# A change to a kernel

A Trainium2 kernel in raw Bass. Each change is traced through the code before it is run; then its result is given, and at the end why.

## The inputs

From the reference program:

~~~python
D_MODEL = 2048
BATCH = 1
SEQ = 256
DEPTH = 2
CHUNK = 64
Q_BLOCK = 128
FOX_HEAD_DIM = 128
FOX_HEADS = D_MODEL // (2 * FOX_HEAD_DIM)
FOX_WIDTH = FOX_HEADS * FOX_HEAD_DIM
CONV_CHANNELS = D_MODEL - FOX_WIDTH
CONV_WIDTH = 31
IN0_WIDTH = 3 * FOX_WIDTH + FOX_HEADS + 2 * CONV_CHANNELS
GDN_HEAD_DIM = 128
GDN_QK_HEADS = D_MODEL // GDN_HEAD_DIM
GDN_V_HEADS = 2 * GDN_QK_HEADS
GDN_QK_WIDTH = GDN_QK_HEADS * GDN_HEAD_DIM
GDN_V_WIDTH = GDN_V_HEADS * GDN_HEAD_DIM
GDN_QKV_WIDTH = 2 * GDN_QK_WIDTH + GDN_V_WIDTH
SHORT_CONV = 4
IN1_WIDTH = GDN_QKV_WIDTH + GDN_V_WIDTH + 2 * GDN_V_HEADS
D_FF = -(-8 * D_MODEL // (3 * 256)) * 256
N_EVEN = (DEPTH + 1) // 2
N_ODD = DEPTH // 2
NORM_EPS = 1e-6
kernel_name = "hybrid_fox_conformer_gdn_trunk"
~~~

The reference program's inputs, by name, type and shape:

~~~text
x: float32 [1, 256, 2048]
norm_mix0: float32 [1, 2048]
w_in0: float32 [1, 2048, 5128]
fgate_bias0: float32 [1, 8]
conv_w0: float32 [1, 31, 1024]
conv_b0: float32 [1, 1024]
conv_ln_g0: float32 [1, 1024]
conv_ln_b0: float32 [1, 1024]
w_out0: float32 [1, 2048, 2048]
norm_mix1: float32 [1, 2048]
w_in1: float32 [1, 2048, 12352]
short_conv1: float32 [1, 4, 8192]
a_log1: float32 [1, 32]
dt_bias1: float32 [1, 32]
o_norm1: float32 [1, 128]
w_out1: float32 [1, 4096, 2048]
norm_ffn: float32 [2, 2048]
w_gate: float32 [2, 2048, 5632]
w_up: float32 [2, 2048, 5632]
w_down: float32 [2, 5632, 2048]
final_norm: float32 [2048]
~~~

## The kernel

This version passes the check below. Parts that the changes do not touch are left out, as marked.

~~~python
import math
from contextlib import ExitStack
import concourse.bass as bass
from concourse import mybir
F32 = mybir.dt.float32
F32R = mybir.dt.float32r
BF16 = mybir.dt.bfloat16
ALU = mybir.AluOpType
ACT = mybir.ActivationFunctionType
AX = mybir.AxisListType
P = 128
T = 256
TT = T // P
D = 2048
KT = D // P
GW = 512
GM = GW // P
NCH = 4
# ... lines 19 to 21 left out
HEADS0 = 8
CONV_W = 31
CT = 8
F_COL = 3 * 1024
GLU_COL = F_COL + HEADS0
QK_HEADS = 16
V_HEADS = 32
# ... lines 29 to 33 left out
G_MIX0, G_MIX1, G_FFN0, G_FFN1, G_FINAL = 0, 16, 32, 48, 64
CB, LG, LB, ON, NVEC = 80, 88, 96, 104, 105
NORM_COL = (G_MIX0, G_FFN0, G_MIX1, G_FFN1, G_FINAL)
class Group:
    def __init__(self, w, col, rhs, kind, kc=4, row=0, step=0, at=0, norm=None, k0=0):
        self.w, self.col, self.rhs, self.kind = w, col, rhs, kind
        self.kc, self.row, self.step, self.at, self.norm, self.k0 = kc, row, step, at, norm, k0
class Segment:
    def __init__(self, name, n, groups, deltanet=False, unrolled=False):
        self.name, self.n, self.groups, self.unrolled = name, n, groups, unrolled
# ... lines 44 to 51 left out
        self.G = s.first + len(s.groups) * i + b
# ... lines 53 to 100 left out
    at = resid = pair = scaled = conv = silu = summed = 0
    for n, s in enumerate(segs):
        s.first, s.scaled, s.conv, s.silu = at, scaled, conv, silu
# ... lines 104 to 110 left out
        s.resid, s.pair = resid, pair
# ... lines 112 to 115 left out
def trunk(nc, x, norm_mix0, w_in0, fgate_bias0, conv_w0, conv_b0, conv_ln_g0, conv_ln_b0, w_out0,
# ... lines 117 to 129 left out
    with ctx:
# ... lines 131 to 135 left out
        def sb(name, shape, dt=F32, at=None):
            size = 2 if dt == BF16 else 4
            for s in shape[1:]:
                size *= s
            if at is None:
                at = region((size + 31) // 32 * 32)
            return nc.alloc_sbuf_tensor_at(name, shape, dt, offset=base + at)
# ... lines 143 to 148 left out
        h_at = region(2 * KT * 2 * T * 4)
        hs = [sb(f"hs{p}", [P, KT, 2, T], F32R, at=h_at + p * 32768) for p in range(2)]
        r_at = region(KT * T * 4)
        xT = sb("xT", [P, KT, T], at=r_at)
        xn_at = region(8192)
        xn = sb("xn", [P, 2, 4, T], at=xn_at)
# ... lines 155 to 158 left out
        sq_acc = sb("sq_acc", [P, T])
# ... lines 160 to 162 left out
        ident = sb("ident", [P, P])
        ones = sb("ones", [P, P])
        triu = sb("triu", [P, P])
        gate_cb = sb("gate_cb", [P, TT, V_HEADS])
        vec = sb("vec", [P, NVEC])
        cw_at = region(1024)
        conv_w = sb("conv_w", [P, CONV_W, CT], at=cw_at)
        short_w = sb("short_w", [P, 4, 64])
        bias = sb("bias", [P, 72])
# ... lines 172 to 175 left out
        h1 = h_at + 32768
# ... lines 177 to 183 left out
        rsum = sb("rsum", [P, 2, TT], at=h1 + 25760)
        rinv = sb("rinv", [P, 2, TT], at=h1 + 25792)
        sp = [sb(f"sp{n}", [P, 64], at=h1 + 28672 + 256 * n) for n in range(8)]
        u_pad = sb("u_pad", [P, CT, CONV_W - 1 + T], at=h_at + 16384)
        u_sq = sb("u_sq", [P, CT, T], at=x_at)
        prod = sb("prod", [P, 2, CT - CONV_DVE, T], at=ut_at)
        conv = sb("conv", [P, CT, T], at=xn_at)
# ... lines 191 to 197 stand in the diff
        wsm = sb("wsm", [P, KT, 64], at=h1 + 16384)
        wsm_s = sb("wsm_s", [P, KT, P], F32R, at=h1 + 20480)
        nar = sb("nar", [P, GW], at=h1 + 30720)
        qk_in = sb("qk_in", [P, 2, SQ, T], at=h_at)
        ys = sb("ys", [P, SQ, T], at=h_at + 4096)
        vs = sb("vs", [P, SV, T], at=h_at + 8192)
        vb = sb("vb", [P, SV, TT, P], at=h_at + 8192)
# ... lines 205 to 214 left out
        I = sb("I", [P, SV, 3, P], at=h_at + 53248)
# ... lines 216 to 229 left out
        ctx.enter_context(nc.sbuf_tensor("arena", [P, top[0] // 4], F32))
        acc = ctx.enter_context(nc.psum_tensor("acc", [P, GM, GW], F32))
        aux = [ctx.enter_context(nc.psum_tensor(f"aux{n}", [P, 512], F32)) for n in range(4)]
        def sem(name):
            return ctx.enter_context(nc.semaphore(name))
# ... lines 235 to 242 stand in the diff
        xn_ready, xsh_ready, xs_ready = sem("xn_ready"), sem("xsh_ready"), sem("xs_ready")
        gate_silu, h_prod, h_hi, h_ready = sem("gate_silu"), sem("h_prod"), sem("h_hi"), sem("h_ready")
        nar_mm, nar_cp = sem("nar_mm"), sem("nar_cp")
        wsm_in, wsm_hi, wsm_lo, wsm_mm = [sem(f"wsm_in{n}") for n in range(2)], sem("wsm_hi"), sem("wsm_lo"), sem("wsm_mm")
        sp_dve, sp_act = sem("sp_dve"), sem("sp_act")
        fox_pe0, fox_cp = sem("fox_pe0"), sem("fox_cp")
        glu_sig, glu_made, conv_step = sem("glu_sig"), sem("glu_made"), sem("conv_step")
        conv_start, conv_act, conv_added = sem("conv_start"), sem("conv_act"), sem("conv_added")
        ln_pe, ln_dve, ln_act = sem("ln_pe"), sem("ln_dve"), sem("ln_act")
        fx_scores, fx_turned, fx_out = sem("fx_scores"), sem("fx_turned"), sem("fx_out")
        fx_biased, fx_masked, fx_max, fx_exp = sem("fx_biased"), sem("fx_masked"), sem("fx_max"), sem("fx_exp")
        fx_recip, fx_normed, fx_copied = sem("fx_recip"), sem("fx_normed"), sem("fx_copied")
        fx_hi, fx_lo, ln_hi, ln_lo = sem("fx_hi"), sem("fx_lo"), sem("ln_hi"), sem("ln_lo")
        gg_pe, gg_dve, gg_act = sem("gg_pe"), sem("gg_dve"), sem("gg_act")
        sc_step, conv_silu = sem("sc_step"), sem("conv_silu")
        l2_act, l2_pe, l2_dve = sem("l2_act"), sem("l2_pe"), sem("l2_dve")
        gd_pe = [sem(f"gd_pe{a}") for a in range(SQ)]
        gd_dve = [sem(f"gd_dve{a}") for a in range(SQ)]
        gd_act = [sem(f"gd_act{a}") for a in range(SQ)]
        gd_pool, inv_dve, rms_o = sem("gd_pool"), sem("inv_dve"), sem("rms_o")
        rows_out, l_rows, i_rows = sem("rows_out"), sem("l_rows"), sem("i_rows")
        ld_out, ld_in, xd_out, xd_in = sem("ld_out"), sem("ld_in"), sem("xd_out"), sem("xd_in")
        pool_mark, act_mark = sem("pool_mark"), sem("act_mark")
        fg_tmp, fox_lf = sem("fg_tmp"), sem("fox_lf")
        og_saved, og_back, scaled = sem("og_saved"), sem("og_back"), sem("scaled")
# ... lines 268 to 274 stand in the diff
            return {"x": xs, "h0": hs[0], "h1": hs[1]}[g.rhs][:, g.k0:]
        def walk(eng, visit, peel_first=True):
            before = None
            for s in segs:
                last = len(s.groups) - 1
# ... lines 280 to 303 left out
        def apart(pool):
            pool.sem_inc(pool_mark, 1)
# ... lines 306 to 324 left out
        def y_bank(g, t):
            return aux[2 * g + t][:] if g < 2 else acc[:, 2 * g - 4 + t, :]
# ... lines 327 to 353 stand in the diff
                sp_e.dma_start(out[0, t * P:(t + 1) * P, :], stage[:, t]).then_inc(out_sent, 16)
            sp_e.wait_ge(out_sent, 16 * TT)
        def pool_program(pool):
            steps = [0]
            def link(ins):
                steps[0] += 1
                ins.then_inc(const_step, 1)
                pool.wait_ge(const_step, steps[0])
            def select(m, pattern, base_, mult, fill=0.0, op=ALU.is_ge):
                link(pool.affine_select(out=m, in_=m, compare_op=op, fill=fill, base=base_,
                                        pattern=pattern, channel_multiplier=mult))
            link(pool.memset(ident[:], 0.0))
            select(ident[:], [[-1, P]], 0, 1, fill=1.0, op=ALU.not_equal)
            link(pool.memset(ones[:], 1.0))
            link(pool.memset(triu[:], 1.0))
            select(triu[:], [[1, P]], 0, -1)
            for n, v in enumerate((EPS, P * EPS, TINY)):
# ... lines 371 to 376 stand in the diff
            def post(here):
                s, i, g, G = here.s, here.i, here.g, here.G
                if g.kind == "resid":
                    R = resid_no(here)
                    for m in range(GM):
# ... lines 382 to 384 left out
                        nc.gpsimd.tensor_tensor(row, row, ut[:, m], ALU.add).then_inc(resid_added, 1)
                    if g.norm is not None:
                        for m in range(GM):
                            n = 16 * g.norm + 4 * i + m
                            pool.wait_ge(resid_added, 4 * R + m + 1)
                            pool.wait_ge(sq_added, n)
                            apart(pool)
                            row = resid_row(here, m)
                            nc.gpsimd.tensor_tensor(sq_one[:], row, row, ALU.mult).then_inc(sq_made, 1)
                            pool.wait_ge(sq_made, n - 15)
                            nc.gpsimd.tensor_tensor(sq_acc[:], sq_acc[:], sq_one[:], ALU.add).then_inc(sq_added, 1)
                if g.kind == "glu_gate":
                    pool.wait_ge(glu_sig, i + 1)
                    nc.gpsimd.tensor_tensor(u_pad[:, 4 * i:4 * i + 4, CONV_W - 1:], gt[:], ut[:],
                                            ALU.mult).then_inc(glu_made, 1)
                if g.kind == "up":
# ... lines 401 to 403 left out
                    nc.gpsimd.tensor_tensor(ut[:], gt[:], ut[:], ALU.mult).then_inc(h_prod, 1)
# ... lines 405 to 414 left out
            def visit(here, before, kc):
# ... lines 416 to 420 left out
                if here.starts and g.kind == "resid" and g.norm is not None:
                    pool.wait_ge(ss_ready, g.norm)
                    pool.memset(sq_acc[:], 0.0).then_inc(sq_zeroed, 1)
                    pool.wait_ge(sq_zeroed, g.norm)
                if s.name == "down2" and s.resid < 16 and here.starts:
                    pool.wait_ge(acc_ready, 4 * s.first)
                    pool.dma_start(wsm[:], w_in1[0, :, BA_COL:BA_COL + 64]
                                   .rearrange("(k p) n -> p k n", p=P)).then_inc(wsm_in[1], 16)
# ... lines 429 to 454 left out
        def scalar_program(act):
            def split_hi(G, c, kc, h):
                if kc == 1 and h == 1:
                    return
                act.wait_ge(raw_in[c], 16 * G + 16)
                if not (isinstance(G, int) and G == 0 and c < 2):
                    if c == 1:
                        act.wait_ge(acc_ready, 4 * G)
                    else:
                        act.wait_ge(w_used, 3 * G + (c - 1 if c else 0))
                k = slice(0, min(2, kc)) if h == 0 else slice(2, kc)
                nc.scalar.activation(w_hi[:, c % 2, k], raw[:, c, k], ACT.Copy).then_inc(hi_ready, 2 if kc == 1 else 1)
            def sums(G, m):
# ... lines 468 to 470 left out
                nc.scalar.activation(tmp[:, m % 2], acc[:, m, T:2 * T], ACT.Copy).then_inc(tmp_ready, 1)
# ... lines 472 to 487 left out
            def gains(here):
                g, i = here.g, here.i
                if g.kind == "resid" and g.norm in (1, 2, 3):
                    n = 4 * g.norm + i
                    act.wait_ge(xn_ready, n + 1)
                    act_apart(act)
                    nc.scalar.activation(xs[:, bass.ds(4 * i, 4), 0, :], xn[:, 0], ACT.Copy).then_inc(xsh_ready, 1)
            def og_upper(c0, count, src):
                for c in range(c0, c0 + count):
                    k = 4 * (c % 4)
# ... lines 498 to 541 stand in the diff
                if s.name == "qkv" and i == 1 and b == 0:
                    steps[0] = fox_act(act)
                ahead = s.name == "out0b" and here.starts
# ... lines 545 to 560 left out
                for c in range(NCH):
                    def split(h):
                        if ahead and c == 0:
                            return
                        if c < NCH - 1:
# ... lines 566 to 575 stand in the diff
                        act.wait_ge(og_back, 32)
                        og_upper(2, 2, qk_old)
                    if s.name == "in1_last" and b == 5 and c in (1, 2):
                        act.wait_ge(og_old_in, 16)
                        act.wait_ge(og_ready, 4)
                        all_heads(act, gd_pe, NP * (SETS - 1) + (P_Z6 if c == 1 else P_O))
                        og_upper(3 + c, 1, og_old)
                    if c == 0 and before is not None:
# ... lines 584 to 601 stand in the diff
                    if s.name == "qkv" and c < NCH - 1:
                        conv_taps_act(act, *ADDS(12 * i + 4 * b + c))
                    if c < NCH - 1:
# ... lines 605 to 615 left out
            nc.scalar.activation(rms_c[:], acc[:, 3, 0:TT], ACT.Sqrt, bias=eps[:, 0:1], scale=1.0 / D).then_inc(y_rms, 1)
# ... lines 617 to 633 left out
        def silu_act(act, here):
# ... lines 635 to 652 left out
            src = gt if here.b in here.s.conv_of else ut
            nc.scalar.activation(dst, src[:], ACT.Silu).then_inc(conv_silu, 1)
        def norm_act(act, n):
            act.wait_ge(ss_ready, n + 1)
            nc.scalar.activation(rms[:], aux[0][:, 0:T], ACT.Sqrt, bias=eps[:, 0:1], scale=1.0 / D).then_inc(rms_ready, 1)
            nc.scalar.activation(rms_c[:], aux[0][:, T:T + TT], ACT.Sqrt, bias=eps[:, 0:1], scale=1.0 / D)\
                .then_inc(rms_ready, 1)
# ... lines 660 to 666 stand in the diff
                if (n, c) == (1, 1):
                    softplus_act(act, 0)
# ... lines 669 to 679 left out
        def small_act(act, which, n):
            act.wait_ge(wsm_in[which], 16)
            nc.scalar.activation(wsm_s[:, :, 0:n], wsm[:, :, 0:n], ACT.Copy).then_inc(wsm_hi, 1)
        def narrow_copy(act, which, n):
            act.wait_ge(nar_mm, which + 1)
            nc.scalar.activation(nar[0:2 * n], aux[2][0:2 * n, :], ACT.Copy).then_inc(nar_cp, 1)
# ... lines 686 to 690 left out
        def fox_gate_act(act):
            act.wait_ge(fox_pe0, 1)
            nc.scalar.activation(ncT[:], aux[1][0:HEADS0, 0:T], ACT.Copy, scale=-math.sqrt(P)).then_inc(fox_cp, 1)
            nc.scalar.activation(cq[:].rearrange("p t h -> p (t h)"), aux[2][:, 0:16], ACT.Copy).then_inc(fox_cp, 1)
        def fox_act(act):
# ... lines 696 to 703 left out
            def turned(n):
                for p in range(2):
                    act.wait_ge(fx_turned, 2 * n + p + 1)
                    nc.scalar.activation(pT[:, p], aux[2 * p + 1][:, 0:384], ACT.Copy).then_inc(fx_copied, 1)
            def high(n):
                for p in range(2):
                    act.wait_ge(fx_out, 2 * n + p + 1)
                    nc.scalar.activation(hs[0][:, 2 * n + p, 0, :], aux[2 * p + 1][:, 0:T], ACT.Copy).then_inc(fx_hi, 1)
            def ln_high(half):
                cs = slice(4 * half, 4 * half + 4)
                for c in range(4 * half, 4 * half + 4):
                    last = nc.scalar.activation(u_sq[:, c], conv[:, c], ACT.Silu, scale=vec[:, LG + c:LG + c + 1],
                                                bias=vec[:, LB + c:LB + c + 1])
                last.then_inc(ln_act, 1)
                act.wait_ge(ln_act, 4 + half)
                nc.scalar.activation(hs[0][:, 8 + 4 * half:12 + 4 * half, 0, :], u_sq[:, cs], ACT.Copy).then_inc(ln_hi, 1)
# ... lines 720 to 746 left out
            for t in range(TT):
                last = nc.scalar.activation(rms[:, t * P:(t + 1) * P], aux[2 * t][:, 384:512], ACT.Sqrt,
                                            bias=eps[:, 0:1], scale=1.0 / 1024)
# ... lines 750 to 858 left out
        def vector_program(dve):
# ... lines 860 to 871 left out
            def room(here, before):
# ... lines 873 to 889 left out
                elif kind.startswith("gdn"):
                    dve.wait_ge(resid_added, 4 * s.resid)
# ... lines 892 to 898 left out
            def gain_split(n, i):
                for k in range(4):
                    kt = 4 * i + k
# ... lines 902 to 904 left out
                last.then_inc(xn_ready, 1)
# ... lines 906 to 909 left out
            def post(here):
# ... lines 911 to 913 left out
                if g.kind == "resid":
                    if g.norm in (1, 2, 3):
                        dve.wait_ge(resid_added, 4 * resid_no(here) + 4)
                        dve.wait_ge(xs_ready, 4 * g.norm + here.i)
# ... lines 918 to 948 left out
            def long_conv(s, i, b, c):
                n = 4 * b + c
                if s.name == "glu" and i == 1:
                    conv_taps_dve(dve, *TAPS(n - 8))
                if s.name == "qkv":
                    n += 12 * i
                    conv_taps_dve(dve, *TAPS(n))
                    if n == 0:
# ... lines 957 to 978 stand in the diff
                if s.name == "qkv" and i == 1 and b == 0:
                    steps[0] = fox_dve(dve)
# ... lines 981 to 994 left out
                for c in range(NCH):
                    def split(h):
                        if ahead and c == 0:
                            return
                        if c < NCH - 1:
                            split_lo(G, c + 1, g.kc, h)
# ... lines 1001 to 1006 stand in the diff
                    if c < NCH - 1 or not on:
                        split(1)
                    if s.name == "in1_last" and b == 2 and c == 1:
# ... lines 1010 to 1029 stand in the diff
                    if c < NCH - 1:
                        long_conv(s, i, b, c)
                        tick(steps, WOVEN(s, i, c, 1))
                    if c < NCH - 1:
# ... lines 1034 to 1060 left out
            for m in range(GM):
                row = xT[:, 4 * i + m]
                dve.wait_ge(acc_free, 4 * here.G + m + 1)
                nc.vector.tensor_tensor(row, row, ut[:, m], ALU.add).then_inc(resid_added, 1)
            dve.wait_ge(resid_added, 4 * R + 4)
            last_rows = xT[:, 4 * i:4 * i + 4]
            nc.vector.tensor_tensor(gt[:], last_rows, last_rows, ALU.mult).then_inc(y_sq, 1)
# ... lines 1068 to 1078 left out
        def first_lower(dve, c):
            dve.wait_ge(xsh_ready, c + 1)
            nc.vector.tensor_tensor(xs[:, 4 * c:4 * c + 4, 1, :], xn[:, c % 2],
                                    xs[:, 4 * c:4 * c + 4, 0, :].bitcast(F32), ALU.subtract).then_inc(xs_ready, 1)
        def norm_dve(dve, n):
            dve.wait_ge(rms_ready, 2 * n + 2)
            nc.vector.reciprocal(rstd[:], rms[:]).then_inc(rstd_ready, 1)
            nc.vector.reciprocal(rstd_c[:], rms_c[:]).then_inc(rstd_ready, 1)
            dve.wait_ge(rstd_ready, 2 * n + 2)
# ... lines 1088 to 1094 stand in the diff
                    fox_gate_dve(dve)
            if here.s.name == "in1_first":
                if (n, c) == (0, 0):
# ... lines 1098 to 1112 left out
        def fox_gate_dve(dve):
# ... lines 1114 to 1128 left out
            nc.vector.tensor_tensor(s0, ps[:, :, 0], s0, ALU.add).then_inc(fg_tmp, 1)
            dve.wait_ge(fg_tmp, 1)
            nc.vector.tensor_tensor(s0, s0, rstd_c[:].unsqueeze(2).to_broadcast([P, TT, HEADS0]), ALU.mult).then_inc(fg_tmp, 1)
            dve.wait_ge(fg_tmp, 2)
            nc.vector.tensor_tensor(s0, s0, fb, ALU.add).then_inc(fg_tmp, 1)
# ... lines 1134 to 1136 left out
            nc.vector.tensor_scalar(logf[:], w2(ln), -1.0, None, ALU.mult).then_inc(fox_lf, 1)
# ... lines 1138 to 1150 left out
        def gates_dve1(dve):
            z, az, e, u, ln, d, m, r = (t[:] for t in sp)
            ps = aux[3][:, 0:256].rearrange("p (t two n) -> p t two n", t=TT, two=2)
            nc.vector.tensor_tensor(small[:], ps[:, :, 0], small[:], ALU.add).then_inc(fg_tmp, 1)
# ... lines 1155 to 1218 left out
        def fox_dve(dve):
# ... lines 1220 to 1246 left out
            def low(n):
# ... lines 1248 to 1304 left out
        def gdn_dve(dve, j):
# ... lines 1306 to 1345 left out
            for a in range(SQ):
# ... lines 1347 to 1349 left out
                for r in range(2):
                    low, high = slice(64 * r, 64 * r + 32), slice(64 * r + 32, 64 * r + 64)
# ... lines 1352 to 1355 left out
                for r in range(2):
                    low, high = slice(64 * r, 64 * r + 32), slice(64 * r + 32, 64 * r + 64)
# ... lines 1358 to 1383 left out
        def invert(dve, j):
# ... lines 1385 to 1407 left out
            def rows(m):
                return m.unsqueeze(2).to_broadcast([P, 8, 8, 8])
            def cols(m):
# ... lines 1411 to 1476 left out
        def rows_load(pool, j, src, dst, landed):
            n = SV * 3 * P
            pool.dma_start(dst[:].rearrange("p h n c -> p (h n c)"),
                           g_rows[src:src + 1, bass.ds(n * j, n)].to_broadcast([P, n])).then_inc(landed, 16)
        def gdn_pool(pool, j):
# ... lines 1482 to 1508 left out
            for half in range(2):
                pool.dma_start(Lb[64 * half:64 * half + 64, 0:1024], l_diag).then_inc(ld_in, 16)
# ... lines 1511 to 1540 left out
        def fox_pool(pool):
            for h in range(HEADS0):
                pool.wait_ge(fx_biased, h + 1)
                w = sc[:, h % 2].rearrange("p t (x c) -> p (t x) c", c=P)[:, 0:4:3, :]
                pool.affine_select(out=w, in_=w, compare_op=ALU.is_ge, fill=NEG, base=0,
# ... lines 1546 to 1573 stand in the diff
                for t in range(TT):
                    last = mm(aux[0][:, T + t:T + t + 1], sq_acc[:, t * P:(t + 1) * P], ones[:, 0:1], start=True, stop=True)
                last.then_inc(ss_ready, 1)
# ... lines 1577 to 1583 left out
            def narrow_turn(which, n):
                pe.wait_ge(nar_cp, which + 1)
                for t in range(TT):
                    o = aux[3][:, 2 * n * t:2 * n * (t + 1)]
                    mm(o, nar[0:2 * n, t * P:(t + 1) * P], ident[0:2 * n, 0:2 * n], start=True, stop=False,
                       skip_group_check=True)
                    last = mm(o[:, 0:n], nar[0:n, T + t * P:T + (t + 1) * P], ident[0:n, 0:n], start=False, stop=True,
# ... lines 1591 to 1597 stand in the diff
                for low, tokens in V_QUARTER if c < NCH - 1 else V_LAST:
                    if low:
                        pe.wait_ge(lo_ready, 8 * G + 2 * c + 2)
                    w = w_lo if low else w_hi
                    for t, k, h in ((t, k, h) for t in tokens for k in range(4) for h in range(1 if low else 2)):
# ... lines 1603 to 1612 left out
            def visit(here, before, kc_):
# ... lines 1614 to 1621 left out
                for c in range(NCH):
# ... lines 1623 to 1626 left out
                    if s.name in NORMED and here.starts:
                        pe.wait_ge(xs_ready, 4 * g.norm + c + 1)
# ... lines 1629 to 1643 left out
                    for low, rows in QUARTER if c < NCH - 1 else LAST_QUARTER:
                        if low:
                            pe.wait_ge(lo_ready, 8 * G + 2 * c + 2)
# ... lines 1647 to 1653 stand in the diff
                            end = kk == NCH * g.kc - 1
                            cols = slice(m * P, (m + 1) * P)
                            if low:
                                last = mm(acc[:, m, T:2 * T], w_lo[:, c % 2, k, cols], r[:, kk, 0], start=False,
                                          stop=end, skip_group_check=True)
                                if c == NCH - 1 and k == g.kc - 1:
                                    last.then_inc(acc_ready, 1)
                                elif c < NCH - 1 and (m, k) == (GM - 1, g.kc - 1):
                                    last.then_inc(w_used, 1)
                            else:
                                mm(acc[:, m, :], w_hi[:, c % 2, k, cols], r[:, kk], start=kk == 0, stop=end,
# ... lines 1665 to 1670 stand in the diff
                        which = int(s.name == "in1_first")
                        if here.starts:
                            narrow(which, (HEADS0, 64)[which], c)
                        if G == s.first + 1 and c == 0:
                            narrow_turn(which, (HEADS0, 64)[which])
# ... lines 1676 to 1691 left out
                if s.name == "in1_first" and n == 1:
# ... lines 1693 to 1695 left out
                    mm(aux[2][:, 0:V_HEADS], ones[:], gate_g[:, 0], start=True, stop=True).then_inc(gg_pe, 1)
# ... lines 1697 to 1716 left out
            pe.wait_ge(sq_added, 16 * 4 + 12)
# ... lines 1718 to 1923 left out
NORMED = ("glu", "gu0", "in1_first")
# ... lines 1925 to 1942 left out
N_CONST = 8
# ... lines 1944 to 1958 left out
def kernel(**inputs):
# ... lines 1960 to 1970 left out
    rows = nc.dram_tensor("g_rows", (2, V_HEADS * 3 * P), _mybir.dt.float32, kind="Internal").ap()
# ... lines 1972 to 1977 left out
~~~

## The check

Each version is built for the chip and then run in the instruction-level simulator with its race detector on. The run must end, and the outputs must be finite and agree with the reference within bounds. A version can fail by a data race, a semaphore race, a deadlock, NaN or inf, wrong values, a read of memory that it has not written, or a refusal by the build. The simulator fills memory that was never written with NaN and refuses most reads of bytes that still belong to an earlier tile.

## Change 1, to the kernel above

~~~diff
--- before.py
+++ after.py
@@ -191,7 +191,8 @@
         sc = sb("sc", [P, 2, 2, T])
         pT = sb("pT", [P, 2, 384], at=h1 + 28672)
         stage = sb("stage", [P, TT, D], at=h1)
-        sq_all = sb("sq_all", [P, KT * T], at=h1)
+        sq_sum = sb("sq_sum", [P, 4 * T], at=h_at + 8192)
+        sq_new = sb("sq_new", [P, 4 * T], at=h_at + 12288)
         xg = sb("xg", [P, KT, T], at=h1 + 16384)
         vrow = sb("vrow", [P, 5, P], at=h_at)
         brow = sb("brow", [1, 72], at=h_at + 4096)
@@ -235,8 +236,10 @@
         raw_in = [sem(f"raw_in{n}") for n in range(NCH)]
         hi_ready, lo_ready, w_used = sem("hi_ready"), sem("lo_ready"), sem("w_used")
         acc_ready, tmp_ready, acc_free = sem("acc_ready"), sem("tmp_ready"), sem("acc_free")
-        const_in, x_in, const_step, const_pe, const_cp = (sem(n) for n in
-            ("const_in", "x_in", "const_step", "const_pe", "const_cp"))
+        const_in, const_step, const_pe, const_cp = (sem(n) for n in
+            ("const_in", "const_step", "const_pe", "const_cp"))
+        x_in = [sem(f"x_in{c}") for c in range(NCH)]
+        gain_in, gain_pe, gain_cp = sem("gain_in"), sem("gain_pe"), sem("gain_cp")
         x_trans, x_copied = sem("x_trans"), sem("x_copied")
         resid_added, sq_made, sq_added = sem("resid_added"), sem("sq_made"), sem("sq_added")
         ss_ready, rms_ready, rstd_ready = sem("ss_ready"), sem("rms_ready"), sem("rstd_ready")
@@ -268,7 +271,7 @@
         og_old_in = sem("og_old_in")
         og_hi, og_ready, sq_zeroed = sem("og_hi"), sem("og_ready"), sem("sq_zeroed")
         y_pe, y_out, out_sent = sem("y_pe"), [sem(f"y_out{t}") for t in range(TT)], sem("out_sent")
-        x_half, sq_tiles, sq_tree = sem("x_half"), sem("sq_tiles"), sem("sq_tree")
+        sq_tiles, sq_tree = sem("sq_tiles"), sem("sq_tree")
         xg_made, xg_last, y_sq, y_ss, y_rms, y_rstd = (sem(n) for n in
             ("xg_made", "xg_last", "y_sq", "y_ss", "y_rms", "y_rstd"))
         def rhs_of(g):
@@ -327,27 +330,53 @@
         def GAIN_AT(s):
             return 0 if s.name in NORMED else 1
         def NORM_AT(s):
-            return 2
+            return 3 if s.first == 0 else 2
+        def norm_here(here, c):
+            if here.s.first == 0:
+                return here.G == 1 and c == 0
+            return here.starts and c == NORM_AT(here.s) and here.s.name in NORMED
+        def x_bank(k):
+            return aux[2 * (k // 4 % 2) + k % 4 // 2][:, k % 2 * T:(k % 2 + 1) * T]
         def tick(steps, n=1):
             for _ in range(n):
                 next(steps[0], None)
         def is_first(G):
             return isinstance(G, int) and G == 0
         def sync_program(sp_e):
-            for half, landed in enumerate((x_half, x_in)):
-                cols = slice(half * D // 2, (half + 1) * D // 2)
-                sp_e.dma_start(stage[:, :, cols], x[0, :, cols].rearrange("(t p) d -> p t d", p=P)).then_inc(landed, 16)
+            def load_x(c):
+                cols = slice(c * GW, (c + 1) * GW)
+                sp_e.dma_start(stage[:, :, cols], x[0, :, cols].rearrange("(t p) d -> p t d", p=P)).then_inc(x_in[c], 16)
+            def load_constants():
+                sp_e.dma_start(wsm[:, :, 0:HEADS0], w_in0[0, :, F_COL:F_COL + HEADS0]
+                               .rearrange("(k p) n -> p k n", p=P)).then_inc(wsm_in[0], 16)
+                rows = [(norm_mix1, G_MIX1, 16), (norm_ffn, G_FFN0, 32), (final_norm, G_FINAL, 16), (conv_b0, CB, 8),
+                        (conv_ln_g0, LG, 8), (conv_ln_b0, LB, 8), (o_norm1, ON, 1)]
+                for src, r, n in rows:
+                    flat = src if len(src.shape) == 1 else src.rearrange("a b -> (a b)")
+                    sp_e.dma_start(vrow[r:r + n, 0, :], flat.rearrange("(a b) -> a b", b=P)).then_inc(const_in, 16)
+                cw = conv_w0[0].rearrange("w (c p) -> (w c) p", p=P)
+                sp_e.dma_start(vrow[0:124, 1, :], cw[0:124]).then_inc(const_in, 16)
+                sp_e.dma_start(vrow[0:124, 2, :], cw[124:248]).then_inc(const_in, 16)
+                sw = short_conv1[0].rearrange("w (c p) -> (w c) p", p=P)
+                sp_e.dma_start(vrow[:, 3, :], sw[0:128]).then_inc(const_in, 16)
+                sp_e.dma_start(vrow[:, 4, :], sw[128:256]).then_inc(const_in, 16)
+                sp_e.dma_start(brow[:, 0:8], fgate_bias0).then_inc(const_in, 16)
+                sp_e.dma_start(brow[:, 8:40], a_log1).then_inc(const_in, 16)
+                sp_e.dma_start(brow[:, 40:72], dt_bias1).then_inc(const_in, 16)
             def load(here, before, kc):
                 g, G = here.g, here.G
                 w = weights[g.w]
                 for c in range(NCH):
-                    if not is_first(G):
+                    if is_first(G):
+                        load_x(c)
+                    else:
                         sp_e.wait_ge(lo_ready, 8 * G + 2 * c - 6)
                     r0 = g.row + c * g.kc * P
                     col = bass.ds(g.col + g.step * here.i, GW)
                     sp_e.dma_start(raw[:, c, 0:g.kc], w[r0:r0 + g.kc * P, col].rearrange("(k p) n -> p k n", p=P))\
                         .then_inc(raw_in[c], 16)
-            sp_e.wait_ge(x_half, 16)
+                if is_first(G):
+                    load_constants()
             walk(sp_e, load, peel_first=False)
             for t in range(TT):
                 sp_e.wait_ge(y_out[t], 4)
@@ -371,6 +400,23 @@
                 link(pool.memset(eps[:, n:n + 1], v))
             assert steps[0] == N_CONST, steps[0]
             link(pool.memset(u_pad[:, :, 0:CONV_W - 1], 0.0))
+            for c in range(NCH):
+                quarter = xT[:, 4 * c:4 * c + 4].rearrange("p k t -> p (k t)")
+                pool.wait_ge(x_copied, 2 * c + 2)
+                if c:
+                    pool.wait_ge(sq_tree, c - 1)
+                apart(pool)
+                nc.gpsimd.tensor_tensor((sq_new if c else sq_sum)[:], quarter, quarter, ALU.mult).then_inc(sq_tiles, 1)
+                if c:
+                    pool.wait_ge(sq_tiles, c + 1)
+                    apart(pool)
+                    nc.gpsimd.tensor_tensor(sq_sum[:], sq_sum[:], sq_new[:], ALU.add).then_inc(sq_tree, 1)
+            pool.wait_ge(sq_tree, 3)
+            apart(pool)
+            nc.gpsimd.tensor_tensor(sq_sum[:, 0:2 * T], sq_sum[:, 0:2 * T], sq_sum[:, 2 * T:4 * T], ALU.add).then_inc(sq_tree, 1)
+            pool.wait_ge(sq_tree, 4)
+            apart(pool)
+            nc.gpsimd.tensor_tensor(sq_acc[:], sq_sum[:, 0:T], sq_sum[:, T:2 * T], ALU.add).then_inc(sq_added, KT)
             def resid_row(here, m):
                 t0 = 4 * (here.g.at if here.s.name == "in1_last" else here.i)
                 return xT[:, bass.ds(t0 + m, 1), :].rearrange("p a t -> p (a t)")
@@ -498,44 +544,29 @@
                     dst = xs if c < 4 else hs[0]
                     a = 4 * (c % 2)
                     nc.scalar.activation(dst[:, k:k + 4, 0, :], src[:, a:a + 4], ACT.Copy).then_inc(og_hi, 1)
-            rows = [(norm_mix0, G_MIX0, 16), (norm_mix1, G_MIX1, 16), (norm_ffn, G_FFN0, 32),
-                    (final_norm, G_FINAL, 16), (conv_b0, CB, 8), (conv_ln_g0, LG, 8), (conv_ln_b0, LB, 8),
-                    (o_norm1, ON, 1)]
-            for src, r, n in rows:
-                flat = src if len(src.shape) == 1 else src.rearrange("a b -> (a b)")
-                act.dma_start(vrow[r:r + n, 0, :], flat.rearrange("(a b) -> a b", b=P)).then_inc(const_in, 16)
-            cw = conv_w0[0].rearrange("w (c p) -> (w c) p", p=P)
-            act.dma_start(vrow[0:124, 1, :], cw[0:124]).then_inc(const_in, 16)
-            act.dma_start(vrow[0:124, 2, :], cw[124:248]).then_inc(const_in, 16)
-            sw = short_conv1[0].rearrange("w (c p) -> (w c) p", p=P)
-            act.dma_start(vrow[:, 3, :], sw[0:128]).then_inc(const_in, 16)
-            act.dma_start(vrow[:, 4, :], sw[128:256]).then_inc(const_in, 16)
-            act.dma_start(brow[:, 0:8], fgate_bias0).then_inc(const_in, 16)
-            act.dma_start(brow[:, 8:40], a_log1).then_inc(const_in, 16)
-            act.dma_start(brow[:, 40:72], dt_bias1).then_inc(const_in, 16)
-            act.dma_start(wsm[:, :, 0:HEADS0], w_in0[0, :, F_COL:F_COL + HEADS0]
-                           .rearrange("(k p) n -> p k n", p=P)).then_inc(wsm_in[0], 16)
-            def x_copy(k):
-                act.wait_ge(x_trans, k // 2 + 1)
-                for h in range(2):
-                    nc.scalar.activation(xT[:, k + h], acc[:, (k // 2) % 4, h * T:(h + 1) * T], ACT.Copy)\
+            act.dma_start(vrow[G_MIX0:G_MIX0 + KT, 0, :], norm_mix0[0].rearrange("(a b) -> a b", b=P)).then_inc(gain_in, 16)
+            def x_copy(c):
+                for n in range(2):
+                    act.wait_ge(x_trans, 2 * c + n + 1)
+                    k = 4 * c + 2 * n
+                    nc.scalar.activation(xT[:, k:k + 2].rearrange("p k t -> p (k t)"), aux[2 * (c % 2) + n][:], ACT.Copy)\
                         .then_inc(x_copied, 1)
-            for k in range(0, 8, 2):
-                x_copy(k)
-            act.wait_ge(const_pe, 6)
-            nc.scalar.activation(vec[:], aux[0][:, 0:NVEC], ACT.Copy).then_inc(const_cp, 1)
-            nc.scalar.activation(conv_w[:].rearrange("p w c -> p (w c)"), aux[1][:, 0:248], ACT.Copy).then_inc(const_cp, 1)
-            nc.scalar.activation(short_w[:].rearrange("p w c -> p (w c)"), aux[2][:, 0:256], ACT.Copy).then_inc(const_cp, 1)
-            nc.scalar.activation(bias[:], aux[3][:, 0:72], ACT.Copy).then_inc(const_cp, 1)
-            for k in range(8, KT, 2):
-                x_copy(k)
-            act.wait_ge(const_step, N_CONST)
-            for c in range(4):
+            def x_high(c):
                 act.wait_ge(xn_ready, c + 1)
                 nc.scalar.activation(xs[:, 4 * c:4 * c + 4, 0, :], xn[:, c % 2], ACT.Copy).then_inc(xsh_ready, 1)
-                if c == 1:
-                    split_hi(0, 0, 4, 0)
-                    split_hi(0, 0, 4, 1)
+            def constants():
+                act.wait_ge(const_pe, 6)
+                nc.scalar.activation(vec[:, KT:NVEC], aux[1][:, 248 + KT:248 + NVEC], ACT.Copy).then_inc(const_cp, 1)
+                nc.scalar.activation(conv_w[:].rearrange("p w c -> p (w c)"), aux[1][:, 0:248], ACT.Copy).then_inc(const_cp, 1)
+                nc.scalar.activation(short_w[:].rearrange("p w c -> p (w c)"), aux[3][:, 0:256], ACT.Copy).then_inc(const_cp, 1)
+                nc.scalar.activation(bias[:], aux[3][:, 256:328], ACT.Copy).then_inc(const_cp, 1)
+            act.wait_ge(const_step, N_CONST)
+            x_copy(0)
+            x_high(0)
+            split_hi(0, 0, 4, 0)
+            split_hi(0, 0, 4, 1)
+            x_copy(1)
+            x_high(1)
             steps = [iter(())]
             def visit(here, before, kc):
                 s, i, b, g, G = here.s, here.i, here.b, here.g, here.G
@@ -566,10 +597,19 @@
                             split_hi(G, c + 1, g.kc, h)
                         elif kc:
                             split_hi(G + 1, 0, kc, h)
+                    if is_first(G - 1) and c == 0:
+                        act.wait_ge(const_cp, 4)
                     split(0)
                     tick(steps, 2 if s.deltanet and c < NCH - 1 else 0)
                     if c < NCH - 1 or not s.deltanet:
                         split(1)
+                    if is_first(G):
+                        if c in (1, 2):
+                            x_high(c + 1)
+                        if c < 2:
+                            x_copy(c + 2)
+                        if c == 3:
+                            constants()
                     if c == 3 and before is not None and before.g.kind.startswith("gdn"):
                         silu_act(act, before)
                     if s.name == "in1_last" and b == 2 and c == 1:
@@ -584,18 +624,13 @@
                         post(before)
                     if c == GAIN_AT(s) and before is not None:
                         gains(before)
-                    if s.name == "glu" and here.starts and c == 0:
-                        for half in range(2):
-                            nc.scalar.activation(sq_all[:, half * 2048:(half + 1) * 2048],
-                                                 xT[:, 8 * half:8 * half + 8].rearrange("p k t -> p (k t)"), ACT.Square)\
-                                .then_inc(sq_tiles, 1)
                     if s is segs[-1] and isinstance(i, int) and i == s.n - 1 and c:
                         act.wait_ge(resid_added, 4 * (s.resid + c))
                         for k in range(4 * c - 4, 4 * c):
                             last = nc.scalar.activation(xg[:, k], xT[:, k], ACT.Copy, scale=vec[:, G_FINAL + k:G_FINAL + k + 1])
                         last.then_inc(xg_made, 1)
-                    if here.starts and c == NORM_AT(s) and g.norm is not None and g.kind != "resid" and s.name in NORMED:
-                        norm_act(act, g.norm)
+                    if norm_here(here, c):
+                        norm_act(act, s.groups[0].norm)
                     narrow_act(act, here, c)
                     if WOVEN(s, i, c):
                         tick(steps)
@@ -660,7 +695,7 @@
         def narrow_act(act, here, c):
             n = here.G - here.s.first
             if here.s.name == "glu":
-                if (n, c) == (0, 2):
+                if (n, c) == (0, 3):
                     small_act(act, 0, HEADS0)
                 if (n, c) == (1, 0):
                     narrow_copy(act, 0, HEADS0)
@@ -957,22 +992,25 @@
                         conv_start_dve(dve)
                     if c < NCH - 1:
                         conv_adds_dve(dve, *ADDS(n))
-            dve.wait_ge(const_step, N_CONST)
-            dve.wait_ge(const_cp, 4)
-            for c in range(4):
-                dve.wait_ge(x_copied, 4 * c + 4)
+            def x_gain(c):
                 if c >= 2:
                     dve.wait_ge(xs_ready, c - 1)
-                for k in range(4):
-                    kt = 4 * c + k
-                    last = nc.vector.tensor_scalar(xn[:, c % 2, k], xT[:, kt], vec[:, G_MIX0 + kt:G_MIX0 + kt + 1], None,
+                for k in range(4 * c, 4 * c + 4):
+                    if k % 2 == 0:
+                        dve.wait_ge(x_trans, k // 2 + 1)
+                    last = nc.vector.tensor_scalar(xn[:, c % 2, k % 4], x_bank(k), vec[:, G_MIX0 + k:G_MIX0 + k + 1], None,
                                                    ALU.mult)
                 last.then_inc(xn_ready, 1)
-                if c >= 1:
-                    first_lower(dve, c - 1)
-            first_lower(dve, 3)
+            dve.wait_ge(const_step, N_CONST)
+            dve.wait_ge(gain_pe, 1)
+            nc.vector.tensor_copy(vec[:, 0:KT], acc[:, 0, 0:KT]).then_inc(gain_cp, 1)
+            dve.wait_ge(gain_cp, 1)
+            x_gain(0)
+            first_lower(dve, 0)
+            x_gain(1)
             split_lo(0, 0, 4, 0)
             split_lo(0, 0, 4, 1)
+            first_lower(dve, 1)
             steps = [iter(())]
             def visit(here, before, kc):
                 s, i, b, g, G = here.s, here.i, here.b, here.g, here.G
@@ -1001,6 +1039,12 @@
                         elif kc:
                             split_lo(G + 1, 0, kc, h)
                     on = s.deltanet
+                    if is_first(G) and c in (1, 2):
+                        first_lower(dve, c + 1)
+                        if c == 1:
+                            x_gain(3)
+                    if is_first(G - 1) and c == 0:
+                        dve.wait_ge(const_cp, 4)
                     tick(steps, 1 if on and c < NCH - 1 else 0)
                     split(0)
                     tick(steps, 1 if on and c < NCH - 1 else 0)
@@ -1010,20 +1054,14 @@
                         og_lower(2, 2, qk_old)
                     if s.name == "in1_last" and b == 5 and c in (1, 2):
                         og_lower(3 + c, 1, og_old)
+                    if is_first(G) and c == 0:
+                        x_gain(2)
+                    if norm_here(here, c):
+                        norm_dve(dve, s.groups[0].norm)
                     if c == 0 and before is not None:
                         post(before)
                     if c == GAIN_AT(s) and before is not None and before.g.kind == "resid" and before.g.norm in (1, 2, 3):
                         gain_lower(before.g.norm, before.i)
-                    if s.name == "glu" and here.starts and c == 0:
-                        dve.wait_ge(sq_tiles, 2)
-                        for n in (2048, 1024, 512):
-                            dve.wait_ge(sq_tree, (2048, 1024, 512).index(n))
-                            nc.vector.tensor_tensor(sq_all[:, 0:n], sq_all[:, 0:n], sq_all[:, n:2 * n], ALU.add)\
-                                .then_inc(sq_tree, 1)
-                        dve.wait_ge(sq_tree, 3)
-                        nc.vector.tensor_tensor(sq_acc[:], sq_all[:, 0:T], sq_all[:, T:2 * T], ALU.add).then_inc(sq_added, KT)
-                    if here.starts and c == NORM_AT(s) and s.name in NORMED:
-                        norm_dve(dve, g.norm)
                     narrow_dve(dve, here, c)
                     if WOVEN(s, i, c):
                         tick(steps)
@@ -1088,7 +1126,7 @@
         def narrow_dve(dve, here, c):
             n = here.G - here.s.first
             if here.s.name == "glu":
-                if (n, c) == (0, 2):
+                if (n, c) == (0, 3):
                     small_lower(dve, 0, HEADS0)
                 if (n, c) == (1, 1):
                     small_dve(dve, 0, HEADS0)
@@ -1546,28 +1584,31 @@
                                    pattern=[[0, TT], [-1, P]], channel_multiplier=1).then_inc(fx_masked, 1)
         def tensor_program(pe):
             mm, tr = nc.tensor.matmul, nc.tensor.transpose
-            def x_turn(k):
-                if k >= 8:
-                    pe.wait_ge(x_copied, k - 6)
-                for h in range(2):
+            def x_turn(c):
+                pe.wait_ge(x_in[c], 16)
+                if c >= 2:
+                    pe.wait_ge(x_copied, 2 * c - 2)
+                    pe.wait_ge(xn_ready, c - 1)
+                for k in range(4 * c, 4 * c + 4):
                     for t in range(TT):
-                        last = tr(acc[:, (k // 2) % 4, h * T + t * P:h * T + (t + 1) * P],
-                                  stage[:, t, (k + h) * P:(k + h + 1) * P], ident[:])
-                last.then_inc(x_trans, 1)
+                        last = tr(x_bank(k)[:, t * P:(t + 1) * P], stage[:, t, k * P:(k + 1) * P], ident[:])
+                    if k % 2:
+                        last.then_inc(x_trans, 1)
+            def constants():
+                pe.wait_ge(const_in, 16 * 14)
+                pe.wait_ge(x_copied, 2 * NCH)
+                pe.wait_ge(xn_ready, NCH)
+                tr(aux[1][:, 248:248 + NVEC], vrow[0:NVEC, 0, :], ident[0:NVEC, 0:NVEC]).then_inc(const_pe, 1)
+                tr(aux[1][:, 0:124], vrow[0:124, 1, :], ident[0:124, 0:124]).then_inc(const_pe, 1)
+                tr(aux[1][:, 124:248], vrow[0:124, 2, :], ident[0:124, 0:124]).then_inc(const_pe, 1)
+                tr(aux[3][:, 0:128], vrow[:, 3, :], ident[:]).then_inc(const_pe, 1)
+                tr(aux[3][:, 128:256], vrow[:, 4, :], ident[:]).then_inc(const_pe, 1)
+                mm(aux[3][:, 256:328], ones[0:1, :], brow[:], start=True, stop=True).then_inc(const_pe, 1)
             pe.wait_ge(const_step, N_CONST_PE)
-            pe.wait_ge(x_half, 16)
-            for k in range(0, 8, 2):
-                x_turn(k)
-            pe.wait_ge(const_in, 16 * 15)
-            tr(aux[0][:, 0:NVEC], vrow[0:NVEC, 0, :], ident[0:NVEC, 0:NVEC]).then_inc(const_pe, 1)
-            tr(aux[1][:, 0:124], vrow[0:124, 1, :], ident[0:124, 0:124]).then_inc(const_pe, 1)
-            tr(aux[1][:, 124:248], vrow[0:124, 2, :], ident[0:124, 0:124]).then_inc(const_pe, 1)
-            tr(aux[2][:, 0:128], vrow[:, 3, :], ident[:]).then_inc(const_pe, 1)
-            tr(aux[2][:, 128:256], vrow[:, 4, :], ident[:]).then_inc(const_pe, 1)
-            mm(aux[3][:, 0:72], ones[0:1, :], brow[:], start=True, stop=True).then_inc(const_pe, 1)
-            pe.wait_ge(x_in, 16)
-            for k in range(8, KT, 2):
-                x_turn(k)
+            pe.wait_ge(gain_in, 16)
+            tr(acc[:, 0, 0:KT], vrow[0:KT, 0, :], ident[0:KT, 0:KT]).then_inc(gain_pe, 1)
+            x_turn(0)
+            x_turn(1)
             def norm(n):
                 pe.wait_ge(sq_added, 16 * n + 16)
                 mm(aux[0][:, 0:T], ones[:], sq_acc[:], start=True, stop=True)
@@ -1591,7 +1632,6 @@
                               skip_group_check=True)
                 last.then_inc(wsm_mm, 1)
             pe.wait_ge(const_step, N_CONST)
-            pe.wait_ge(const_cp, 4)
             steps = [iter(())]
             def values(here, c):
                 G = here.G
@@ -1647,7 +1687,7 @@
                         for n, (m, k) in enumerate((m, k) for m in rows for k in range(g.kc)):
                             if c == 0 and not low and k == 0:
                                 if is_first(G):
-                                    pe.wait_ge(x_copied, KT)
+                                    pe.wait_ge(gain_cp, 1)
                                 else:
                                     pe.wait_ge(acc_free, 4 * G + m - 3)
                             kk = g.kc * c + k
@@ -1665,6 +1705,12 @@
                                    skip_group_check=True)
                             if s.deltanet and n % 8 in ((7,) if low else (3, 7)):
                                 tick(steps)
+                        if is_first(G) and c < 2 and not low:
+                            x_turn(c + 2)
+                    if is_first(G) and c == 2:
+                        constants()
+                    if is_first(G - 1) and c == 0:
+                        pe.wait_ge(const_cp, 4)
                     if s.name in NORMED and here.starts and c == NORM_AT(s):
                         norm(g.norm)
                     if s.name in ("glu", "in1_first"):
~~~

### Trace

1. Diff, in order.
- Buffers: `sq_all` goes; `sq_sum` at h_at+8192 and `sq_new` at h_at+12288 come, 4096 bytes each.
- Semaphores: `x_in` becomes four; `gain_in`, `gain_pe`, `gain_cp` are new; `x_half` goes.
- Helpers: `NORM_AT` gives 3 for the first segment, `norm_here` gives G 1, c 0 there, `x_bank` maps k to `aux`.
- Sync: x quarters interleave with the G 0 weights, then wsm and 14 constant loads.
- Pool: squares and tree into `sq_acc`.
- ACT: 16-row gain load, `x_copy`, `x_high`, `constants`, moved `norm_act`, `small_act` at (0,3).
- DVE: gain copy, `x_gain` from PSUM, moved `first_lower` and `norm_dve`, `small_lower` at (0,3).
- PE: gain transpose into `acc` bank 0, `x_turn` through `aux`, late `constants`, changed waits.

2. Space. `vrow` is 5*128*4 = 2560 bytes from h_at and `brow` starts at h_at+4096. The sums fill 8192 to 16384, where `u_pad` begins. `stage` fills h1 to h1+16384, where `wsm` begins. No startup buffers overlap.

3. Constants. The seven vector rows, two conv, two short and three bias loads make 14, matching `pe.wait_ge(const_in, 16 * 14)`. Rows 0 to 15 come under `gain_in`, waited by PE earlier. `aux[1]` is filled to 248+105 = 353 columns and `aux[3]` to 328, inside 512. ACT reads 264 to 352 into vec[16:105], and DVE wrote vec[0:16]. Names and sources agree.

4. Gain path. PE writes `acc[:, 0, 0:KT]`, DVE copies it after `gain_pe`, then waits `gain_cp` 1 before using `vec` as a scalar pointer. The first matmul also waits `gain_cp` 1, so bank 0 is free.

5. Pool tree. c=0 waits `x_copied` 2 and makes `sq_tiles` 1. c=1 waits 4, makes `sq_tiles` 2, then `sq_tree` 1. c=2 waits `sq_tree` 1, c=3 waits 2, and the folds wait 3 and 4. The final add gives `sq_added` 16, which `norm(0)` waits for. All operands are SBUF, legal for GpSimd. Every reuse of `sq_new` follows the add that read it.

6. `x_turn` banks. c=0 uses aux 0 and 1, c=1 uses aux 2 and 3, c=2 returns to aux 0 and 1 after `x_copied` 2 and `xn_ready` 1, and c=3 waits 4 and 2. Both readers of each old bank are covered. Could `x_turn` be issued twice per c? The contents of `QUARTER` are left out, so this rests on one high entry per c.

7. Can ACT and DVE meet in one `aux` bank? ACT copies aux[0] after `x_trans` 1, and DVE `x_gain(0)` reads aux[0] after the same value. Nothing separates these reads. The Trainium skill's PSUM page says that two different engines reading one bank and quadrant at once collide on the chip, read against read included. It is a timing-dependent hazard. Both accesses only read, so there is no conflicting value, and whether the simulator's detector reports it is not shown.

8. Startup waits, G 0. DVE: `x_gain(0)`, `first_lower(0)` on `xsh_ready` 1, `x_gain(1)`, splits, `first_lower(1)`. ACT gives `xsh_ready` 1 straight after `x_copy(0)`. At c=0 PE runs `x_turn(2)`, ACT `x_copy(2)`, DVE `x_gain(2)`. At c=1 DVE first waits `xsh_ready` 3; ACT gives it after the chunk 2 split, which needs `w_used` 1. PE reaches that with chunk 0's low half, already made. `x_gain(3)` then waits `x_trans` 7 from PE's c=1 high pass, whose inputs exist. At c=2 DVE waits `xsh_ready` 4; ACT waits `xn_ready` 4, already issued by DVE at c=1. No cycle through here.

9. Late constants. PE after c=2 waits `x_copied` 8 and `xn_ready` 4, both due by then. ACT copies them at c=3. PE waits `const_cp` 4 at G 1, c 0 before `narrow_turn` reuses aux[3]. `norm(0)` at G 0, c 3 writes aux[0], whose last x readers are covered by those same two PE waits. The body of `narrow` is left out, so its exact c is not judged.

10. Sync. `is_first(G)` now also decides whether x is loaded. With `peel_first=False`, is G the integer 0 in the first segment? The walk body is left out; it is not taken as a fault.

11. The moved norm. For the first segment `norm_here` is true at `here.G == 1 and c == 0`. The old place was G 0, c 2, two steps before any post of group 0. Both engines now run it in the c at which `before` (group 0) is posted, so order within that c matters.

12. DVE at G 1, c 0: splits, then `if norm_here(here, c): norm_dve(...)`, then `if c == 0 and before is not None: post(before)`. `norm_dve` begins with `dve.wait_ge(rms_ready, 2 * n + 2)`, value 2. DVE cannot start its post of group 0 until ACT has run both square roots.

13. ACT at G 1, c 0: splits, then `post(before)`, gains, the last-segment block, and only then `if norm_here(here, c): norm_act(...)`. `norm_act` is the only printed source of `rms_ready` 1 and 2. ACT must therefore finish post of group 0 before DVE can start its own.

14. Can ACT finish that post alone? `sums` copies `acc[:, m, T:2 * T]` to `tmp[:, m % 2]` and increments `tmp_ready`, with GM = 4. m=0 fills slot 0 and m=1 slot 1. m=2 overwrites slot 0, so it has to follow DVE's consumption of m=0. The exact wait is in omitted lines 468 to 470; the body of ACT's post is in omitted lines 472 to 487. Two slots for four rows in a race-free version require such a wait.

15. The cycle, if ACT's post makes these copies and DVE's post consumes them: ACT at `sums(0, 2)` needs DVE's post, m=0; DVE stands in `norm_dve` on `rms_ready` 2; ACT's `norm_act` is behind `sums(0, 2)`. ScalarE and VectorE are strict FIFO by the skill, and a blocked wait holds the stream. PE and Pool give neither signal: PE's `ss_ready` feeds `norm_act`. Later segments keep c = 2 of the first group, so they do not meet this order.

16. Weighing. The cycle of step 15, if the two posts make and consume these copies, is independent of timing once the slot wait exists. The bank meeting of step 7 comes earlier, but depends on the detector counting reads against reads. Steps 6 and 10 rest on lines not shown. The forecast is that the run stops at G 1, c 0, with ACT in the second use of a `tmp` slot and DVE waiting for `rms_ready`.

Verdict before the run: it deadlocks (chance of passing: 17 in 100).

### Result

The version failed with a data race.

~~~text
PsumBankConflict: PSUM bank conflict (core 0): Activation READ(aux0) and the earlier DVE READ(aux0) both use PSUM bank 4, partitions 0-31, and nothing orders them: the earlier instruction is DVE instruction #3 and engine Activation is only synchronized with DVE instructions through #0.
Prior Instruction I-7663 : DVE TensorScalarPtr out=[dt.float32@xn_56_set+256:[[2048, 128], [1, 256]]] in=[dt.float32@aux0_set+256:[[512, 128], [1, 256]], dt.float32@vec_68_set+1:[[105, 128], [1, 1]]] op0=AluOpType.mult reverse0=False op1=AluOpType.bypass reverse1=False apply_transpose=False is_tensor_scalar_addr=False is_scalar_tensor_tensor=False is_tensor_tensor_scan=False negate_second_output=False 
Current Instruction I-2973 : ACT Activation wait:S[x_trans]>=1 out=[dt.float32@xT_55_set:[[4096, 128], [1, 512]]] in=[dt.float32@aux0_set:[[512, 128], [1, 512]], 0, 1, 0] func=ActivationFunctionType.Copy  update:S[x_copied]++1
~~~

## Trying a fix

Step 7: the message's Activation read of `aux0` after `x_trans` 1 and DVE instruction #3, bank 4, are its unordered pair. `x_gain` must wait for `x_copied`, counted per bank, at every quarter. Steps 12 to 15's hidden order fault is mended too, by `norm_act` before `post`.

~~~diff
--- before.py
+++ after.py
@@ -621,4 +621,6 @@
                         all_heads(act, gd_pe, NP * (SETS - 1) + (P_Z6 if c == 1 else P_O))
                         og_upper(3 + c, 1, og_old)
+                    if norm_here(here, c):
+                        norm_act(act, s.groups[0].norm)
                     if c == 0 and before is not None:
                         post(before)
@@ -630,6 +632,4 @@
                             last = nc.scalar.activation(xg[:, k], xT[:, k], ACT.Copy, scale=vec[:, G_FINAL + k:G_FINAL + k + 1])
                         last.then_inc(xg_made, 1)
-                    if norm_here(here, c):
-                        norm_act(act, s.groups[0].norm)
                     narrow_act(act, here, c)
                     if WOVEN(s, i, c):
@@ -998,5 +998,5 @@
                 for k in range(4 * c, 4 * c + 4):
                     if k % 2 == 0:
-                        dve.wait_ge(x_trans, k // 2 + 1)
+                        dve.wait_ge(x_copied, k // 2 + 1)
                     last = nc.vector.tensor_scalar(xn[:, c % 2, k % 4], x_bank(k), vec[:, G_MIX0 + k:G_MIX0 + k + 1], None,
                                                    ALU.mult)
~~~

Copy 2c+n+1 reads the bank of k = 4c+2n, so `x_copied` k // 2 + 1 orders both readers at all four quarters. ACT issues each copy before any wait on that quarter's `xn_ready`, so no cycle arises. `norm_act` needs only `ss_ready` 1 from G 0, c 3, and then frees DVE's post. The left-out bodies of `narrow` and `post` and the contents of `QUARTER` remain the risk; a pass is likelier than not. Chance of passing: 72 in 100.

The patched version passed the check.

The run confirms that `x_copied`, counted per bank, orders the two readers, and that the waits end; the version was not run on a chip. The patch cures the fault and gives up the overlap of the two reads of one bank. Reading `xT[:, k]` on DVE after the same `x_copied` wait would mend it too. "hidden order fault is mended too" is unproven: no run showed that fault or tested the `norm_act` move alone, and it was a guess at left-out lines.

## Why change 1 failed

The rule is in the message and on the Trainium skill's PSUM page: two different engines must not access one bank and quadrant at once, reads included. A wait of both readers on the producer does not order them against each other. A chip would be harmed whenever the reads overlap: the page measured `PSUM_COLLISION` and wrong data for a ScalarE read against a VectorE read.

Before the change, DVE waited `x_copied` and read `xT` in SBUF, so ACT was the sole reader of the x tiles in PSUM.

The trace in hindsight. Step 7 had the exact pair and discounted it: "Both accesses only read, so there is no conflicting value". The page it cited says that colliding readers mostly get wrong data. The check named in advance fails a data race without saying whether two reads of one bank count; the result shows that they do.

Steps 14 and 15 built a deadlock on a wait inferred from "Two slots for four rows", without a printed line that shows the wait, or that ACT's `post` makes these copies. The runs do not bear that cycle out: the first stopped at startup, and the patched version moves `norm_act` ahead of `post`, so its pass cannot show that the old order hangs. Step 16 ranked this inference above a printed hazard that is met at startup.

Step 8 says that `x_gain(3)` waits `x_trans` 7; in the failing version it waits 7 and then 8. Both come from the same `x_turn(3)`, so its conclusion stands.

To carry over. When a change moves an operand read from an SBUF copy to the PSUM bank that another engine is copying, check that a semaphore orders the two readers against each other wherever they share a quadrant of the bank, whatever columns they read; a shared wait on the producer does not, and on trn2 two reads can collide.
